# A change to a kernel

A Trainium2 kernel in Tile. Each change is traced through the code before it is run; then its result is given, and at the end why.

## The inputs

From the reference program:

~~~python
D_MODEL = 1024
BATCH = 1
SEQ = 1024
DEPTH = 1
N_META = 16
SB_HEADS = 8
SB_HEAD_DIM = 64
SB_WIDTH = SB_HEADS * SB_HEAD_DIM
SB_BLOCK = 128
GDN_HEADS = 4
GDN_HEAD_DIM = 128
GDN_WIDTH = GDN_HEADS * GDN_HEAD_DIM
GDN_CHUNK = 64
CONV_WIDTH = 4
MIX_WIDTH = SB_WIDTH + GDN_WIDTH
IN_WIDTH = 3 * SB_WIDTH + 4 * GDN_WIDTH + 2 * GDN_HEADS
N_GROUPS = 4
EXPERTS_PER_GROUP = 8
N_EXPERTS = N_GROUPS * EXPERTS_PER_GROUP
TOP_K = 2
D_EXPERT = 256
LN_EPS = 1e-5
RMS_EPS = 1e-6
DEEPNORM_ALPHA = float((2 * DEPTH) ** 0.25)
DEEPNORM_BETA = float((8 * DEPTH) ** -0.25)
kernel_name = "hymba_stickbreak_gdn_hmoe_deepnorm"
_first_inputs = setup_inputs
_narrow_inputs = setup_inputs
~~~

The reference program's inputs, by name, type and shape:

~~~text
x: float32 [1, 1024, 1024]
meta_tokens: float32 [16, 1024]
ln_in_g: float32 [1024]
ln_in_b: float32 [1024]
w_in: float32 [1, 1024, 3592]
conv_w: float32 [1, 4, 1536]
a_log: float32 [1, 4]
dt_bias: float32 [1, 4]
sb_norm_g: float32 [1, 64]
gdn_norm_g: float32 [1, 128]
w_out: float32 [1, 1024, 1024]
ln1_g: float32 [1, 1024]
ln1_b: float32 [1, 1024]
w_group: float32 [1, 1024, 4]
b_group: float32 [1, 4]
w_expert: float32 [1, 1024, 32]
b_expert: float32 [1, 32]
w1: float32 [1, 32, 1024, 256]
w3: float32 [1, 32, 1024, 256]
w2: float32 [1, 32, 256, 1024]
ln2_g: float32 [1, 1024]
ln2_b: float32 [1, 1024]
~~~

## The kernel

This version passes the check below. Parts that the changes do not touch are left out, as marked.

~~~python
from contextlib import ExitStack
import concourse.bass as bass
import concourse.tile as tile
from concourse import mybir
from concourse._compat import with_exitstack
from concourse.masks import make_identity
F32 = mybir.dt.float32
F32R = mybir.dt.float32r
I32 = mybir.dt.int32
AF = mybir.ActivationFunctionType
ALU = mybir.AluOpType
AX = mybir.AxisListType.X
PSUM = bass.MemoryType.PSUM
DRAM = bass.MemoryType.DRAM
P = 128
D = 1024
KT = 8
SEQ = 1024
NT = 8
NM = 16
L = SEQ + NM
HA = 8
DH = 64
HG = 4
NE = 32
# ... lines 26 to 32 stand in the diff
RBF, VBF = 2, 2
# ... lines 34 to 56 stand in the diff
RT = 2
GB = 3 * HA * DH
LN_EPS = 1e-5
RMS_EPS = 1e-6
# ... lines 61 to 67 stand in the diff
ALPHA = float(2.0 ** 0.25)
SCALE = DH ** -0.5
CH = [(0, 348), (348, 346), (694, 346)]
def span(t):
    return (NM, 0) if t == NT else (P, NM + t * P)
class Trunk:
    def __init__(self, ctx, tc, a, out, dump):
        self.ctx, self.tc, self.nc, self.a, self.out, self.dump = ctx, tc, tc.nc, a, out, dump
    def pool(self, name, side, **kw):
        return self.tc.tile_pool(name=name, bufs=1, side=side, reuse_waits="tile", **kw)
    def psum(self, name):
        return self.tc.tile_pool(name=name, bufs=1, space=PSUM, reuse_waits="tile")
    def bcast(self, ap1d, n):
        return bass.AP(tensor=ap1d.tensor, offset=ap1d.offset, ap=[[0, P], [1, n]])
    def split(self, src, hi, lo, eng=None):
        self.nc.scalar.activation(hi, src, AF.Copy)
        (eng or self.nc.vector).tensor_tensor(lo, src, hi.bitcast(F32), op=ALU.subtract)
    def rsqrt_into(self, o, ss, scale, eps):
        n, p = ss.shape[-1], ss.shape[0]
        self.nc.vector.tensor_scalar(o, ss, float(scale), float(eps), op0=ALU.mult, op1=ALU.add)
        self.nc.gpsimd.tensor_tensor(o, o, self.mhalf[:p, :1].to_broadcast([p, n]), op=ALU.pow)
    def ln_stats(self, src, p, eps=LN_EPS, raw=False):
        nc, small = self.nc, self.small
        st = small.tile([P, 2, 6], F32, name="lnst")
        for c in range(2):
            nc.vector.bn_stats(st[:p, c], src[:p, c * 512:(c + 1) * 512])
        mv = small.tile([P, 2], F32, name="lnmv")
        nc.vector.bn_aggr(mv[:p], st[:p].rearrange("p a b -> p (a b)"))
        rs = small.tile([P, 2], F32, name="lnrs")
        self.rsqrt_into(rs[:p, 0:1], mv[:p, 1:2], 1.0, eps)
        if raw:
            return mv, rs
        nc.vector.scalar_tensor_tensor(rs[:p, 1:2], mv[:p, 0:1], -1.0, rs[:p, 0:1],
                                       op0=ALU.mult, op1=ALU.mult)
        return rs
    def ln_apply(self, src, p, rs, xn):
        return self.nc.scalar.activation(xn[:p], src[:p], AF.Identity, bias=rs[:p, 1:2], scale=rs[:p, 0:1])
    def consts(self):
        nc, ctx, tc = self.nc, self.ctx, self.tc
        cst = ctx.enter_context(tc.tile_pool(name="cst", bufs=1))
        self.dram = dram = ctx.enter_context(tc.tile_pool(name="dram", bufs=1, space=DRAM))
        self.small = ctx.enter_context(tc.tile_pool(name="small", bufs=3))
        self.ident = cst.tile([P, P], F32, name="ident")
        make_identity(nc, self.ident)
# ... lines 112 to 117 left out
        self.hscr = dram.tile([SEQ, D], F32, name="hscr")
        self.zgd = dram.tile([SEQ, 512], F32, name="zgd")
        self.kqvd = dram.tile([P, 3 * HG, L], F32, name="kqvd")
        self.qkd = dram.tile([HA, 2, P, L], F32, name="qkd")
# ... lines 122 to 128 stand in the diff
        self.tri = vp.tile([P, P], F32, name="tri")
        nc.gpsimd.affine_select(out=self.tri, in_=self.ones, pattern=[[1, P]], compare_op=ALU.is_ge,
                                fill=0.0, base=0, channel_multiplier=-1)
        self.ba = vp.tile([P, NT + 1, 2 * HG], F32, name="ba")
        nc.gpsimd.memset(self.ba[:, NT, :], 0.0)
        self.rows = {n: vp.tile([P, NT + 1, HG], F32, name=n) for n in
                     ("beta", "g", "gc", "gl", "egc", "ege", "egl", "rk", "rq", "ca", "c1", "c2", "s1", "s2",
                      "t1", "t2", "egn")}
    def route_tiles(self):
        hp = self.ctx.enter_context(self.pool("res", "left"))
        self.gate = hp.tile([P, NT, 2], F32, name="gate")
        self.pose = hp.tile([P, NT, 2], F32, name="pose")
        self.oh = hp.tile([P, NT, 2, NE], F32, name="oh")
        self.val = hp.tile([P, NT], F32, name="val")
# ... lines 143 to 150 left out
    def proj_tok(self, wh, wl, n, t, o, w0=0):
# ... lines 152 to 154 left out
        for kt in range(KT):
# ... lines 156 to 160 left out
    def proj_feat(self, w, c, o):
        nc = self.nc
        wh, wl = w
        c0, n = CH[c]
        for kt in range(KT):
# ... lines 166 to 168 left out
    def load_w(self, wp, src, n, tag, bufs):
        raw = wp.tile([P, KT, n], F32, name=tag + "r", bufs=bufs)
        self.nc.sync.dma_start(raw, src)
        return raw
    def split_w(self, wp, raw, n, tag, bufs):
        wh = wp.tile([P, KT, n], F32R, name=tag + "h", bufs=bufs)
        wl = wp.tile([P, KT, n], F32R, name=tag + "l", bufs=bufs)
# ... lines 176 to 179 left out
    def phase1(self):
# ... lines 181 to 184 left out
        hp = es.enter_context(self.pool("hT", "right"))
# ... lines 186 to 188 left out
        ps = es.enter_context(self.psum("ps1"))
# ... lines 190 to 234 left out
                    tp = ps.tile([P, 4, P], F32, name="tp", bufs=4)
# ... lines 236 to 269 left out
                    tp = ps.tile([P, 4, P], F32, name="tp", bufs=4).rearrange("p a b -> p (a b)")
                    nc.tensor.matmul(tp, self.ones[:1, :], dst[:1, cs], start=True, stop=True)
                    nc.scalar.activation(dst[:, cs], tp, AF.Copy)
            wvs = [[wp.tile([P, KT, 256], F32R, name=f"wv{x}", bufs=2) for x in "hl"] for _ in range(2)]
# ... lines 274 to 343 left out
        al = self.small.tile([P, 2 * HG], F32, name="al", bufs=1)
# ... lines 345 to 357 left out
            pg = ps.tile([P, 4, P], F32, name="tp", bufs=4)
# ... lines 359 to 380 left out
        v, s1, s2 = [r[n][:, :NT] for n in ("rq", "s1", "s2")]
# ... lines 382 to 384 left out
        nc.gpsimd.tensor_tensor(s2, s1, s1, op=ALU.mult)
    def phase1b(self, es, ps):
        nc, tc, a, r, small = self.nc, self.tc, self.a, self.rows, self.small
# ... lines 388 to 390 left out
        raws, ws = {}, {}
# ... lines 392 to 435 left out
        bp, gp = [None], [None]
# ... lines 437 to 450 left out
        pg = ps.tile([P, 4, P], F32, name="tp", bufs=4)
# ... lines 452 to 454 left out
            tk = ps.tile([P, 4, P], F32, name="tp", bufs=4)
            sq = pool.tile([P, P], F32, name="sq", bufs=1)
# ... lines 457 to 466 left out
            pb = ps.tile([P, 4, P], F32, name="tp", bufs=4)
# ... lines 468 to 484 left out
            pk = ps.tile([P, 4, P], F32, name="tp", bufs=4)
            for h in range(HG):
                nc.tensor.matmul(pk[:p, h, :p], kt[:, h, :p], kt[:, h, :p], start=True, stop=True)
            A = bp[0].tile([P, HG, P], F32, name="A", bufs=2)
# ... lines 489 to 495 left out
        def gl(t):
            _, off = span(t)
            kq = ks[t] = gp[0].tile([P, 2 * HG, P], F32, name="kq", bufs=2)
            nc.sync.dma_start(kq, self.kqvd[:, :2 * HG, off:off + P])
        def gbuild(t):
            kq = ks.pop(t)
            pq = ps.tile([P, 4, P], F32, name="tp", bufs=4)
            for h in range(HG):
                nc.tensor.matmul(pq[:, h], kq[:, h], kq[:, HG + h], start=True, stop=True)
            G = gp[0].tile([P, HG, P], F32, name="G", bufs=2)
# ... lines 506 to 511 left out
        bs, fs, gs = ExitStack(), ExitStack(), ExitStack()
# ... lines 513 to 520 left out
        qk, solve, invert, meta = self.qk_stage(ps, ws, prep_load, prep_split, qp)
        def chain():
# ... lines 523 to 557 left out
            yield from invert()
        inv = chain()
        step = [0]
        conv = {s: i for s, (k, i) in enumerate(jobs) if k == "g"}
        for s, (k, i) in enumerate(jobs + [("", 0)] * 2):
            for c, _ in enumerate(cv0(s, i) if k == "g" else qk(s, i) if k == "q" else range(3)):
                step[0] = s
                if s > HG:
                    for _ in range(CA if s <= 2 * HG else CB):
                        next(inv, None)
                if c == 0:
                    if s - 1 in conv:
                        cv1(conv[s - 1])
                        cv2(conv[s - 1])
# ... lines 572 to 578 stand in the diff
    def qk_stage(self, ps, ws, prep_load, prep_split, qp):
        nc, r = self.nc, self.rows
        B = 32
        def qk(i, h):
            hi = qp.tile([P, L], F32R, name="qhi", bufs=1)
            lo = qp.tile([P, L], F32R, name="qlo", bufs=1)
            for c, (c0, n) in enumerate(CH):
                o = ps.tile([P, 512], F32, name="pj", bufs=3)
                self.proj_feat(ws[i], c, o)
                self.split(o[:, :n], hi[:, c0:c0 + n], lo[:, c0:c0 + n])
# ... lines 589 to 592 left out
            eng = nc.scalar if h in QSC else nc.sync
            eng.dma_start(self.qkd[h, 0], hi.bitcast(F32))
            eng.dma_start(self.qkd[h, 1], lo.bitcast(F32))
        def subst(sp, src, p, n, xdst, xtdst):
# ... lines 597 to 604 left out
            for j in range(n - 1):
                m = n - 1 - j
                tv = tmp[:p, :m, :j + 1]
# ... lines 608 to 619 left out
        def levels(lp, w):
# ... lines 621 to 623 left out
            A = lp.tile([P, 8, P], F32, name="Al", bufs=2)
# ... lines 625 to 634 left out
            pp = ps.tile([P, 8, 64], F32, name="tp", bufs=4)
# ... lines 636 to 647 left out
            pz = ps.tile([P, 8, 64], F32, name="tp", bufs=4)
# ... lines 649 to 659 left out
            pp = ps.tile([P, 8, 64], F32, name="tp", bufs=4)
# ... lines 661 to 665 left out
            pz = ps.tile([P, 8, 64], F32, name="tp", bufs=4)
# ... lines 667 to 685 left out
        def uw(lp, t, Z):
            p, _ = span(t)
            kv = kvs.pop(t)
            o = lp.tile([P, 3 * HG, P], F32, name="kuw", bufs=2)
            tk = ps.tile([P, 4, P], F32, name="tp", bufs=4)
            for h in range(HG):
                nc.tensor.transpose(tk[:p, h], kv[:, h, :p], self.ident)
            tv = ps.tile([P, 4, P], F32, name="tp", bufs=4)
# ... lines 694 to 706 left out
                pw = ps.tile([P, 4, P], F32, name="tp", bufs=4)
# ... lines 708 to 710 left out
            pu = ps.tile([P, 4, P], F32, name="tp", bufs=4)
# ... lines 712 to 717 left out
        def invert():
            with self.pool("lev", "right") as lp:
# ... lines 720 to 723 left out
                yield from uw(lp, NT, Zm)
                for w in range(NT // 2):
                    for Z in levels(lp, w):
                        yield
                    for t in (2 * w, 2 * w + 1):
                        if t + 1 < NT:
                            kv_load(lp, t + 1)
                        yield from uw(lp, t, Z[:, t % 2 * HG:(t % 2 + 1) * HG])
        def meta(sp):
            def ld(ab):
# ... lines 734 to 752 stand in the diff
        es, zs, gs_, os_, hs_ = [ExitStack() for _ in range(5)]
        ps = zs.enter_context(self.psum("ps2"))
        ZC, TBC = [Z1], [TB]
        ap = es.enter_context(self.pool("att", "left"))
        self.wos = ExitStack()
        wp = self.wp = self.wos.enter_context(self.pool("wo", "right"))
        wo = {}
        for k in (4, 6):
            w = [wp.tile([P, 4, 512], F32R, name=f"wo{k}{x}") for x in "hl"]
            for i in range(4):
                wo[k + i // 2, i % 2] = [v[:, i] for v in w]
        for s in range(2):
            for k in range(4):
                wo[k, s] = [wp.tile([P, 512], F32R, name="w13" + x, bufs=8) for x in "hl"]
        hp = hs_.enter_context(self.pool("half", "right"))
        gp = gs_.enter_context(self.pool("gdn", "right"))
# ... lines 769 to 781 stand in the diff
            mm = ap.tile([P, WU], F32, name="mm", bufs=MB)
            be = ap.tile([P, WU], F32, name="be", bufs=BB)
            for c0 in range((N - 1) // zc * zc, -1, -zc):
                c1 = min(N, c0 + zc)
# ... lines 786 to 792 stand in the diff
                            for k, st_ in ((kh, True), (kl, False)):
                                nc.tensor.matmul(z[:, s0 - c0:s1 - c0], q, k[:, s0 - b0:s1 - b0],
                                                 start=st_, stop=not st_)
                nc.scalar.activation(mm[:, c0:c1], z[:, :c1 - c0], AF.Sigmoid, scale=-SCALE)
                nc.scalar.activation(be[:, c0:c1], z[:, :c1 - c0], AF.Sigmoid, scale=SCALE)
            for v, fill in ((mm, 1.0), (be, 0.0)):
                for e in (N, ns[0]):
                    nc.gpsimd.affine_select(out=v[:, e - P:e], in_=v[:, e - P:e], pattern=[[-1, P]],
                                            compare_op=ALU.is_gt, fill=fill, base=0, channel_multiplier=1)
            st[h, u] = (mm, be)
        def at_b(h, u):
            mm, be = st[h, u]
# ... lines 805 to 813 left out
        def at_c(h, u):
            mm, be = st.pop((h, u))
            ns = widths(u)
            bl_ = blocks(u)
            wts_ = []
            for g0_ in range(0, len(bl_), 8):
                wt = ap.tile([P, 8, P], F32, name="wt", bufs=WB)
                for g in range(g0_, min(g0_ + 8, len(bl_)), 4):
                    bs = bl_[g:g + 4]
                    tp = ps.tile([P, 4, P], F32, name="tp", bufs=TBC[0])
                    for j, (kb, i) in enumerate(bs):
                        c = ns[0] * i + NM + kb * P
                        nc.tensor.transpose(tp[:, j], be[:, c:c + P], self.ident)
                    nc.scalar.activation(wt[:, g - g0_:g - g0_ + len(bs)], tp[:, :len(bs)], AF.Copy)
                wts_ += [wt[:, j] for j in range(8)]
            tp = ps.tile([P, 4, P], F32, name="tp", bufs=TBC[0])
            for i in range(2):
                nc.tensor.transpose(tp[:NM, i], be[:, ns[0] * i:ns[0] * i + NM], self.ident)
            wm = ap.tile([NM, 2, P], F32, name="wm", bufs=1)
# ... lines 833 to 839 stand in the diff
            hs = slice(h * DH, (h + 1) * DH)
            wt, wm = st.pop((h, u, "w"))
            for i in range(2):
                nc.tensor.matmul(op[i * DH:(i + 1) * DH], vm[:, hs], wm[:, i], start=True, stop=False)
# ... lines 844 to 877 stand in the diff
            nc.sync.dma_start(raw, a["w_out"][:, WK[i // 4] + i // 2 % 2, c:c + 512])
            return raw
        def wo_split(i, raw):
            self.split(raw, *wo[WK[i // 4] + i // 2 % 2, i % 2])
        ch, SS = {}, [None]
        def col(ap2, p):
            return ap2[:p, :, None].to_broadcast([p, HG, P])
        def tg():
            return ps.tile([P, 4, P], F32, name="tg", bufs=TG)
        def g_load(t):
            p, off = span(t)
            c = ch[t] = {}
            c["kuw"] = k = gp.tile([P, 3 * HG, P], F32, name="kuw", bufs=KB)
            ks = slice(HG if t == NT - 1 else 0, (2 if t == NT else 3) * HG)
            nc.sync.dma_start(k[:p, ks], self.kud[:p, t, ks])
            c["ke"], c["u"], c["w"] = [k[:, i * HG:(i + 1) * HG] for i in range(3)]
            if t == NT:
                return
            c["q"] = gp.tile([P, HG, P], F32, name="q", bufs=2)
# ... lines 897 to 903 stand in the diff
            if t == NT:
                c["v"] = c["u"]
                return
# ... lines 907 to 909 left out
            c["v"] = gp.tile([P, HG, P], F32, name="v", bufs=2)
            nc.vector.tensor_tensor(c["v"], pv, c["u"], op=ALU.add)
# ... lines 912 to 936 left out
                nc.tensor.matmul(po[:, h], c["G"][:, h], c["v"][:, h], start=True, stop=True)
            nc.vector.tensor_tensor(c["o"], po, c["o"], op=ALU.add)
        def g4(t):
# ... lines 940 to 943 left out
            sq = gp.tile([P, HG, P], F32, name="mg", bufs=1)
# ... lines 945 to 947 left out
            nc.vector.tensor_tensor(f, f, r["s2"][:, t], op=ALU.mult)
            self.rsqrt_into(f, f, 1.0 / P, RMS_EPS)
            nc.vector.tensor_tensor(f, f, r["s1"][:, t], op=ALU.mult)
            mg = gp.tile([P, HG, P], F32, name="mg", bufs=1).rearrange("p h d -> p (h d)")
            mv = mg.rearrange("p (h d) -> p h d", h=HG)
            nc.gpsimd.tensor_tensor(mv, o1, col(f, P), op=ALU.mult)
            nc.gpsimd.tensor_tensor(mg, mg, c["zg"], op=ALU.mult)
# ... lines 955 to 971 left out
        F = 512
        self.h1d = self.dram.tile([SEQ, D], F32, name="h1d")
        self.res = self.dram.tile([SEQ, D], F32, name="res")
# ... lines 975 to 982 left out
        nc.gpsimd.memset(acc, 0.0)
        T = [dict() for _ in range(NT)]
        gdone = [0]
# ... lines 986 to 992 stand in the diff
            O["wr"] = op.tile([P, KT, 36], F32, name="wr")
            O["br"] = op.tile([P, 36], F32, name="br")
            O["triS"] = op.tile([P, P], F32, name="triS")
# ... lines 996 to 1000 left out
            nc.sync.dma_start(O["g1"], self.bcast(a["ln1_g"], D))
            nc.sync.dma_start(O["b1"], self.bcast(a["ln1_b"], D))
            nc.sync.dma_start(O["wr"], a["w_r"])
            nc.sync.dma_start(O["br"], self.bcast(a["b_r"], 36))
# ... lines 1005 to 1008 left out
            O["wg"] = op.tile([P, KT, 36], F32, name="wg")
        def fold():
            O["cg"] = cg = O["op"].tile([P, 2, 36], F32, name="cg")
            gb, wg = O["gb"], O["wg"]
            nc.gpsimd.tensor_tensor(wg, O["wr"], gb[:, 0, :, None].to_broadcast([P, KT, 36]), op=ALU.mult)
            pc = ps.tile([P, 4, P], F32, name=TQ[0], bufs=TQ[1])
            for kt in range(KT):
                nc.tensor.matmul(pc[:, 0, :36], ones, wg[:, kt], start=(kt == 0), stop=(kt == KT - 1))
            for kt in range(KT):
                nc.tensor.matmul(pc[:, 1, :36], gb[:, 1, kt:kt + 1].to_broadcast([P, P]), O["wr"][:, kt],
                                 start=(kt == 0), stop=(kt == KT - 1))
            nc.vector.tensor_copy(cg, pc[:, :2, :36])
            nc.vector.tensor_tensor(cg[:, 1], cg[:, 1], O["br"], op=ALU.add)
        def ht_load(t):
            T[t]["ht"] = ht = hp.tile([P, D], F32, name="ht", bufs=HB)
            nc.sync.dma_start(ht, self.hscr[t * P:(t + 1) * P, :])
# ... lines 1025 to 1098 stand in the diff
                tp = ps.tile([P, 4, P], F32, name=TQ[0], bufs=TQ[1])
                for j in range(4):
                    kt = g * 4 + j
# ... lines 1102 to 1116 stand in the diff
            n = t1 - t0
            ts = slice(t0, t1)
            rp = O["op"]
            def tl(name, *shape):
                return rp.tile([P, RT] + list(shape), F32, name=name, bufs=3 if name == "fm" else 1)[:, :n]
            def bc(ap2, k):
                return ap2[:, :, None].to_broadcast([P, n, k])
# ... lines 1124 to 1137 left out
            lg = O["lg"][:, ts]
# ... lines 1139 to 1162 left out
            for t in range(n):
                for k in range(2):
                    nc.vector.tensor_tensor(oh[:, t0 + t, k].rearrange("p (g e) -> p g e", g=4),
                                            oh4[:, t, :, None].to_broadcast([P, 4, 8]),
                                            oe[k][:, t:t + 1, :].to_broadcast([P, 4, 8]), op=ALU.mult)
            ohs, rv = O["ohs"], O["rv"]
            nc.vector.tensor_tensor(ohs[:, ts], oh[:, ts, 0], oh[:, ts, 1], op=ALU.add)
# ... lines 1170 to 1172 left out
            nc.vector.tensor_reduce(sx, ex, axis=AX, op=ALU.add)
            nc.vector.tensor_scalar(sx, sx, ALPHA, None, op0=ALU.mult)
            nc.vector.reciprocal(sx, sx)
            nc.vector.tensor_tensor(gate[:, ts], gate[:, ts], bc(sx, 2), op=ALU.mult)
            for i, v in ((0, val[:, ts, None, None].to_broadcast([P, n, 2, NE])),
                         (1, gate[:, ts, :, None].to_broadcast([P, n, 2, NE]))):
                nc.vector.tensor_tensor(rv[:, ts, :, i], oh[:, ts], v, op=ALU.mult)
# ... lines 1180 to 1186 stand in the diff
                nc.tensor.matmul(ppv[:, t + 1:], ones, ohs[:, t0 + t:t0 + t + 1].to_broadcast([P, n - 1 - t, NE]),
                                 start=False, stop=False)
            nc.tensor.matmul(ppv, ones, cum[:, None, :].to_broadcast([P, n, NE]), start=False, stop=True)
            px = O["op"].tile([P, PX, 2, NE], F32, name="px", bufs=1)[:, :n]
            nc.vector.tensor_tensor(px, oh[:, ts], ppv[:, :, None, :].to_broadcast([P, n, 2, NE]), op=ALU.mult)
# ... lines 1192 to 1198 stand in the diff
                    nc.vector.tensor_scalar(ohp, slots, pose[:, t, k:k + 1], None, op0=ALU.is_equal)
# ... lines 1200 to 1224 stand in the diff
                pre(s)
                with tc.high_priority(offset=AO):
                    if 0 <= s - 3 < N:
                        at_d(*units[s - 3])
                    if 0 <= s - 2 < N:
                        at_c(*units[s - 2])
                    if AB and 0 <= s - 1 < N:
                        at_b(*units[s - 1])
                    if AB and s < N:
                        at_a(*units[s])
                mid(s)
                with tc.high_priority(offset=AO):
                    if not AB and 0 <= s - 1 < N:
                        at_b(*units[s - 1])
# ... lines 1239 to 1281 stand in the diff
        ps = zs2.enter_context(self.psum("ps4"))
        TQ[:] = ["tq", 3, "o", 4]
# ... lines 1284 to 1306 stand in the diff
        nc.vector.tensor_scalar(n1, pn[:, :NE], 127.0, None, op0=ALU.add)
        nc.vector.tensor_scalar(n1, n1, 7, None, op0=ALU.logical_shift_right)
        nc.vector.tensor_scalar(self.nx, n1, -1.0, 0.0, op0=ALU.add, op1=ALU.max)
        nc.vector.tensor_tensor_scan(self.ob, self.nx, self.nx, 0.0, op0=ALU.add, op1=ALU.bypass)
# ... lines 1311 to 1316 stand in the diff
    def load_raw(self, n=1, eng=None):
        order = [(0, 0), (0, 1)] + [w for e in range(1, NE) for w in ((e, 0), (e, 1), (e - 1, 2))] + [(NE - 1, 2)]
        for _ in range(n):
            i = len(self.raws)
            if i == 3 * NE:
                return
            j = i % (RA + RB + 4 + RC) - 4
            if j < 0:
                raw = self.wp.tile([P, 4, 512], F32, name=f"wo{8 + j // 2 * 2}{'hl'[j % 2]}")
            else:
                k = 0 if j < RA else 1 if j < RA + RB else 2
                raw = self.rawp[k].tile([P, 4, 512], F32, name="raw", bufs=(RA, RB, RC)[k])
            e, c = order[len(self.raws)]
            (eng or self.nc.sync).dma_start(raw, self.a["w13"][e][:, c * 4:c * 4 + 4] if c < 2 else self.a["w2"][e])
            self.raws[e, c] = raw
    def split_k(self, raws, ks, pieces, pool=(), last=False):
        nc = self.nc
        for k in ks:
            raw = raws[k // 4][:, k % 4]
            if k in NAT:
                pieces[k] = raw
                continue
            pl, w = (self.wp, ("w13", 8)) if k < KT or last else (self.mp, ("w2", 4))
            wh, wl = [pl.tile([P, 512], F32R, name=w[0] + x, bufs=w[1]) for x in "hl"]
            nc.scalar.activation(wh, raw, AF.Copy)
            (nc.gpsimd if k in pool else nc.vector).tensor_tensor(wl, raw, wh.bitcast(F32), op=ALU.subtract)
            pieces[k] = (wh, wl)
    def raws_of(self, e):
        return [self.raws.get((e, c)) for c in range(3)]
# ... lines 1346 to 1350 left out
    def phase4(self):
        nc, a, tc = self.nc, self.a, self.tc
        F = 512
# ... lines 1354 to 1358 left out
        ps = pss.enter_context(self.psum("ps4"))
# ... lines 1360 to 1364 left out
        def loads(w13, w2):
            raws = []
            for s in range(3):
                raw = self.rawp[0].tile([P, 4, F], F32, name="raw", bufs=RA)
                nc.sync.dma_start(raw, w13[:, s * 4:s * 4 + 4] if s < 2 else w2)
                raws.append(raw)
            return raws
# ... lines 1372 to 1375 left out
        def xpose(x):
            tps = []
            for g in range(2):
                tp = ps.tile([P, 4, P], F32, name="tp", bufs=2)
                for j in range(4):
                    kt = g * 4 + j
# ... lines 1382 to 1416 left out
            al = mp.tile([P, 2, P], F32R, name="al", bufs=1)
# ... lines 1418 to 1423 left out
                py = ps.tile([P, F], F32, name="py", bufs=3)
# ... lines 1425 to 1500 left out
        ys.append([fp.tile([P, D], F32R, name=f"y{x}") for x in "hl"])
# ... lines 1502 to 1510 left out
        sq = mp.tile([P, KT, P], F32R, name="xh", bufs=1).rearrange("p a b -> p (a b)")
# ... lines 1512 to 1541 left out
            pa = ps.tile([P, 512], F32, name="py", bufs=3)
# ... lines 1543 to 1582 left out
        st = [fp.tile([P, 4], F32, name=f"st{t}") for t in range(NT)]
        rs = [fp.tile([P, 2], F32, name=f"rs{t}") for t in range(NT)]
# ... lines 1585 to 1669 left out
~~~

## The check

Each version is built for the chip and then run in the instruction-level simulator with its race detector on. The run must end, and the outputs must be finite and agree with the reference within bounds. A version can fail by a data race, a semaphore race, a deadlock, NaN or inf, wrong values, a read of memory that it has not written, or a refusal by the build. The simulator fills memory that was never written with NaN and refuses most reads of bytes that still belong to an earlier tile. Tile gives a tile its slot at its first write; tiles of one tag take their slots in the order in which the code first writes them, while other ready work may be reordered; a deadlock over slots is found when the kernel is built.

## Change 1, to the kernel above

~~~diff
--- before.py
+++ after.py
@@ -26,7 +26,6 @@
 DE = 256
 NTH = NT * HG
 WK = (4, 6, 0, 2)
-U1 = 24
 XTB = 6
 DVF = (0, 1)
 WVP, LX, LX2, GD = ((0, 1),), 1, 3, 1
@@ -34,23 +33,16 @@
 TV, TO = (4, 6, 7), (0, 0.75, 1.25, 2.5, 3.25, 4, 4.75)
 TA = (0, 1, 2, 3, 4, 5, 6, 7)
 SP0 = 0
-PX, CH_ = 6, 4
-H0, HG_, GS = 10, (1, 2), (3, 1)
+PX = 2
+PS, PN = 14, (3, 5)
 XB2, MH = 2, 2
 RX = 1
-SPH = (0, 2, 4, 6, 6, 8, 8)
-SEQ3 = "A1 L4 b04 B1 L4 H5 A9 a46 L3 G3 b46 H6 p0 G9 B9 a67 p1 |0 O2 O1 H7 O9 p2 R3 b68 p5"
 XN = 3
 YB = 2
-SPK = (0, 1, 2, 3, 4, 5, 6, 7)
-SPK1 = ()
 NAT = (6, 7)
 HB, WS = 3, 2
-PGN = (1, 1, 1, 3, 3, 3, 3, 3, 3, 3, 3)
 TB2 = 2
 TG, Z1 = 2, 512
-Q1 = 6 * P
-G2 = 3
 WU = 2 * NM + 15 * P
 MB, BB, WB, TB = 2, 2, 2, 3
 RA, RB, RC = 5, 6, 2
@@ -61,7 +53,6 @@
 CA, CB = 2, 2
 SCR = 2048
 GQ = 1
-LH = ((), (0, 1))
 QSC = (7,)
 KB = 2
 AO, AB = 100, 0
@@ -122,7 +113,6 @@
         self.Ad = dram.tile([P, NTH, P], F32, name="Ad")
         self.Gd = dram.tile([P, NTH, P], F32, name="Gd")
         self.kud = dram.tile([P, NT + 1, 3 * HG, P], F32, name="kud")
-        self.mixa = [dram.tile([Q1, n], F32, name=f"mixa{i}") for i, n in enumerate((384, 128))]
         self.mixg = dram.tile([SEQ, 512], F32, name="mixg")
         self.route_tiles()
         vp = self.vp = self.stack_v.enter_context(self.pool("attv", "left"))
@@ -572,7 +562,7 @@
             if s == 3 * HG + 3:
                 self.aqk = self.stack_v.enter_context(self.pool("aqk", "left"))
                 self.qk = {}
-                self.load_h(0, 0, Q1)
+                self.load_h(0, 0)
         for _ in inv:
             pass
         xs.close()
@@ -734,19 +724,19 @@
                 nc.sync.dma_start(ab[:HG], self.md[0])
             yield from subst(sp, ld, HG, NM, None, self.md[1].rearrange("h i c -> h (i c)"))
         return qk, solve, invert, meta
-    def load_h(self, h, q0, nq):
+    def load_h(self, h, u):
         nc = self.nc
-        nk = NM + q0 + nq
-        qk = self.aqk.tile([P, Q1 + 2 * (NM + Q1)], F32R, name="qk", bufs=2)
+        nq, nk, q0 = 2 * P, NM + (2 * u + 2) * P, NM + 2 * u * P
+        qk = self.aqk.tile([P, 2 * P + 2 * L], F32R, name="qk", bufs=2)
         qs, kh, kl = qk[:, :nq], qk[:, nq:nq + nk], qk[:, nq + nk:nq + 2 * nk]
         for s in range(2):
             hs = slice(s * DH, (s + 1) * DH)
-            nc.sync.dma_start(qs[hs].bitcast(F32), self.qkd[h, s, 0:DH, NM + q0:NM + q0 + nq])
+            nc.sync.dma_start(qs[hs].bitcast(F32), self.qkd[h, s, 0:DH, q0:q0 + nq])
         for s in range(2):
             hs = slice(s * DH, (s + 1) * DH)
             last = nc.sync.dma_start(qk[hs, nq:nq + 2 * nk].rearrange("p (s n) -> p s n", s=2).bitcast(F32),
                                      self.qkd[h, :, DH:, :nk].rearrange("s p n -> p s n"))
-        self.qk[h, q0] = (qs, kh, kl)
+        self.qk[h, u] = (qs, kh, kl)
         return last
     def phase2(self):
         nc, tc, a, r, small = self.nc, self.tc, self.a, self.rows, self.small
@@ -769,13 +759,12 @@
         gs = ap.tile([P, DH], F32, name="gs")
         nc.sync.dma_start(gs, self.bcast(a["sb_norm_g"], DH))
         vt, vm = self.vt, self.vm
-        qk, st, pvs = self.qk, {}, {}
+        qk, st, pvs, MS, adone = self.qk, {}, {}, {}, [0]
         load_h = self.load_h
         def widths(u):
             return [NM + P * (2 * u + 1 + i) for i in range(2)]
         def at_a(h, u):
-            q0 = 0 if 2 * u * P < Q1 else Q1
-            qs, kh, kl = qk[h, q0]
+            qs, kh, kl = qk.pop((h, u))
             zc = ZC[0]
             ns = widths(u)
             N = sum(ns)
@@ -786,7 +775,7 @@
                 z = ps.tile([P, zc], F32, name="z", bufs=2)
                 for i in (1, 0):
                     b0 = ns[0] * i
-                    q = qs[:, (2 * u + i) * P - q0:(2 * u + i + 1) * P - q0]
+                    q = qs[:, i * P:(i + 1) * P]
                     for lo in range(c0, c1, 512):
                         s0, s1 = max(lo, b0), min(lo + 512, c1, b0 + ns[i])
                         if s0 < s1:
@@ -833,7 +822,7 @@
             nc.scalar.activation(wm, tp[:NM, :2], AF.Copy)
             st[h, u, "w"] = (wts_, wm)
         def at_d(h, u):
-            j = u if u < 3 else h % 4
+            j = h % 4
             if j == 0:
                 pvs[0] = ps.tile([P, 4, P], F32, name="pv", bufs=1)
             op = pvs[0][:, j]
@@ -844,34 +833,28 @@
             for (kb, i), w in zip(blocks(u), wt):
                 nc.tensor.matmul(op[i * DH:(i + 1) * DH], vt[:, kb, hs], w,
                                  start=False, stop=(kb == 2 * u + i))
-            if u < 3 and j == 2:
-                at_e(3)
-                m, c = (0, h * DH) if h < 6 else (1, (h - 6) * DH)
-                nc.sync.dma_start(self.mixa[m].rearrange("(t p) c -> p t c", p=P)[:, :, c:c + DH], st["mo"])
-            elif j == 3:
-                at_e(4, h // 4)
-        def at_e(n, g=None):
+            if j == 3:
+                at_e(u, h // 4)
+        def at_e(u, g):
+            if g == 0:
+                MS[u] = [ap.tile([P, 512], F32, name=f"ms{i}", bufs=2) for i in range(2)]
             os_ = ap.tile([P, 4, P], F32, name="os")
-            nc.scalar.activation(os_[:, :n], pvs[0][:, :n], AF.Copy)
+            nc.scalar.activation(os_, pvs[0], AF.Copy)
             tp = ps.tile([P, 4, P], F32, name="tp", bufs=TBC[0])
-            for u in range(n):
-                nc.tensor.transpose(tp[:, u], os_[:, u], self.ident)
-            tv = tp[:, :n].rearrange("p u (i d) -> p (u i) d", d=DH)
-            sq = ap.tile([P, 4, P], F32, name="os").rearrange("p u (i d) -> p (u i) d", d=DH)[:, :2 * n]
+            for j in range(4):
+                nc.tensor.transpose(tp[:, j], os_[:, j], self.ident)
+            tv = tp.rearrange("p u (i d) -> p (u i) d", d=DH)
+            sq = ap.tile([P, 4, P], F32, name="os").rearrange("p u (i d) -> p (u i) d", d=DH)
             nc.scalar.activation(sq, tv, AF.Square)
-            rs = small.tile([P, NT], F32, name="ars")[:, :2 * n]
+            rs = small.tile([P, NT], F32, name="ars")
             nc.vector.tensor_reduce(rs, sq, axis=AX, op=ALU.add)
             self.rsqrt_into(rs, rs, 1.0 / DH, RMS_EPS)
-            nc.vector.tensor_tensor(sq, tv, rs[:, :, None].to_broadcast([P, 2 * n, DH]), op=ALU.mult)
-            if g is None:
-                nc.gpsimd.tensor_tensor(sq, sq, gs[:, None, :].to_broadcast([P, 2 * n, DH]), op=ALU.mult)
-                st["mo"] = sq
-                return
+            nc.vector.tensor_tensor(sq, tv, rs[:, :, None].to_broadcast([P, NT, DH]), op=ALU.mult)
             for i in range(2):
-                eng = nc.gpsimd if i else nc.vector
-                eng.tensor_tensor(O["ms"][i][:, g * 256:(g + 1) * 256].rearrange("p (h d) -> p h d", d=DH),
-                                  sq.rearrange("p (h i) d -> p h i d", i=2)[:, :, i],
-                                  gs[:, None, :].to_broadcast([P, 4, DH]), op=ALU.mult)
+                nc.vector.tensor_tensor(MS[u][i][:, g * 256:(g + 1) * 256].rearrange("p (h d) -> p h d", d=DH),
+                                        sq.rearrange("p (h i) d -> p h i d", i=2)[:, :, i],
+                                        gs[:, None, :].to_broadcast([P, 4, DH]), op=ALU.mult)
+            adone[0] = 2 * u + g + 1
         def wo_load(i):
             raw = hp.tile([P, 512], F32, name="wst", bufs=1)
             c = i % 2 * 512
@@ -897,7 +880,7 @@
             nc.sync.dma_start(c["q"], self.kqvd[:, HG:2 * HG, off:off + p])
             c["G"] = gp.tile([P, HG, P], F32, name="G", bufs=2)
             nc.sync.dma_start(c["G"], self.Gd[:, t * HG:(t + 1) * HG, :])
-            c["zg"] = gp.tile([P, 512], F32, name="zg", bufs=2)
+            c["zg"] = gp.tile([P, 512], F32, name="zg", bufs=1)
             nc.sync.dma_start(c["zg"], self.zgd[t * P:(t + 1) * P, :])
         def g1(t):
             c, S = ch[t], SS[0]
@@ -986,7 +969,6 @@
         O, TQ = {}, ["tp", TB, "tg", TG]
         def open_out():
             op = O["op"] = os_.enter_context(self.pool("outp", "right"))
-            O["ms"] = [op.tile([P, 512], F32, name=f"ms{i}") for i in range(2)]
             O["lg"] = op.tile([P, NT, 36], F32, name="lg")
             O["g1"] = op.tile([P, D], F32, name="g1")
             O["b1"] = op.tile([P, D], F32, name="b1")
@@ -1025,74 +1007,108 @@
         def mix_load(t):
             T[t]["mg"] = mg = hp.tile([P, 512], F32, name="mxg", bufs=XB2)
             nc.sync.dma_start(mg, self.mixg[t * P:(t + 1) * P, :])
-        def mix_split(t, mx):
-            m = [hp.tile([P, 4, P], F32R, name=f"m{x}", bufs=MH) for x in "hl"]
+        def mix_split(parts):
+            n = sum(j1 - j0 for _, j0, j1 in parts)
+            m = [hp.tile([P, 4, P], F32R, name=f"m{x}", bufs=MH)[:, :n] for x in "hl"]
             tp = ps.tile([P, 4, P], F32, name=TQ[0], bufs=TQ[1])
-            for j in range(4):
-                nc.tensor.transpose(tp[:, j], mx[:, j * P:(j + 1) * P], self.ident)
-            self.split(tp, *m)
-            T[t]["m"] = m
-        def omm(t, s, k0, al):
-            ht, (mh, ml) = T[t]["ht"], T[t]["m"]
+            i = 0
+            for mx, j0, j1 in parts:
+                for j in range(j0, j1):
+                    nc.tensor.transpose(tp[:, i], mx[:, j * P:(j + 1) * P], self.ident)
+                    i += 1
+            self.split(tp[:, :n], *m)
+            return m
+        def omm(t, s, terms, al):
+            ht = T[t]["ht"]
             o = ps.tile([P, 4, P], F32, name=TQ[2], bufs=TQ[3]).rearrange("p a b -> p (a b)")
             ns = slice(s * F, (s + 1) * F)
-            for j in range(4):
-                wh, wl = wo[k0 + j, s]
-                nc.tensor.matmul(o, mh[:, j], wh, start=(j == 0), stop=False)
+            for i, (k, (mh, ml), j) in enumerate(terms):
+                wh, wl = wo[k, s]
+                nc.tensor.matmul(o, mh[:, j], wh, start=(i == 0), stop=False)
                 nc.tensor.matmul(o, mh[:, j], wl, start=False, stop=False)
-                nc.tensor.matmul(o, ml[:, j], wh, start=False, stop=(j == 3))
+                nc.tensor.matmul(o, ml[:, j], wh, start=False, stop=(i == len(terms) - 1))
             nc.vector.scalar_tensor_tensor(ht[:, ns], ht[:, ns], al, o, op0=ALU.mult, op1=ALU.add)
-        def hgen():
-            while gdone[0] < 1:
-                yield
-            mix_load(0)
-            ht_load(0)
-            for t in range(NT):
-                mix_split(t, T[t]["mg"])
-                yield
-                omm(t, 0, 4, ALPHA)
-                if t + 1 < NT:
-                    while gdone[0] < t + 2:
-                        yield
-                    mix_load(t + 1)
-                    ht_load(t + 1)
-                yield
-                omm(t, 1, 4, ALPHA)
-                nc.sync.dma_start(self.hscr[t * P:(t + 1) * P, :], T[t]["ht"])
-                yield
-        def s0(t):
-            ht_load(t)
-            if t < 6:
-                ma = O["op"].tile([P, 512], F32, name="mxa", bufs=1)
-                nc.sync.dma_start(ma[:, :384], self.mixa[0][t * P:(t + 1) * P, :])
-                nc.sync.dma_start(ma[:, 384:], self.mixa[1][t * P:(t + 1) * P, :])
-            else:
-                ma = O["ms"][t - 6]
-            yield
-            mix_split(t, ma)
-        def s1(t):
-            c = T[t]
-            ht = c["ht"]
-            for s in range(2):
-                omm(t, s, 0, 1.0)
-                yield
-            if t < 6:
-                rs = self.ln_stats(ht, P)
-                self.ln_apply(ht, P, rs, ht)
-                for v, w in ((O["g1"], ALU.mult), (O["b1"], ALU.add)):
-                    nc.vector.tensor_tensor(ht, ht, v, op=w)
-            else:
-                c["st"] = mv, rs = self.ln_stats(ht, P, raw=True)
-                yield
-                nc.vector.scalar_tensor_tensor(rs[:, 1:2], mv[:, 0:1], -1.0, rs[:, 0:1], op0=ALU.mult, op1=ALU.mult)
-                self.ln_apply(ht, P, rs, ht)
-                for v, w in ((O["g1"], ALU.mult), (O["b1"], ALU.add)):
-                    for h in range(2):
-                        (nc.gpsimd if h in LH[t - 6] else nc.vector).tensor_tensor(
-                            ht[:, h * F:(h + 1) * F], ht[:, h * F:(h + 1) * F], v[:, h * F:(h + 1) * F], op=w)
+        def norm1(t):
+            ht = T[t]["ht"]
+            mv, rs = T[t]["st"]
+            for h in range(2):
+                ns = slice(h * F, (h + 1) * F)
+                nc.vector.scalar_tensor_tensor(ht[:, ns], ht[:, ns], mv[:, 0:1], O["g1"][:, ns],
+                                               op0=ALU.subtract, op1=ALU.mult)
+            for h in range(2):
+                ns = slice(h * F, (h + 1) * F)
+                nc.vector.scalar_tensor_tensor(ht[:, ns], ht[:, ns], rs[:, 0:1], O["b1"][:, ns],
+                                               op0=ALU.mult, op1=ALU.add)
             nc.sync.dma_start(self.h1d[t * P:(t + 1) * P, :], ht)
             nc.sync.dma_start(self.res[t * P:(t + 1) * P, :], ht)
-        def s2(t):
+        def ogen(t):
+            u, i = t // 2, t % 2
+            mg = mix_split([(T[t]["mg"], 0, 4)])
+            yield
+            terms = [(4 + j, mg, j) for j in range(4)]
+            if t >= 4:
+                for s in range(2):
+                    omm(t, s, terms, ALPHA)
+                    yield
+                return
+            ma = mix_split([(MS[u][i], 0, 4)])
+            yield
+            for s in range(2):
+                omm(t, s, terms + [(j, ma, j) for j in range(4)], ALPHA)
+                yield
+            yield from fin1(t)
+        def fin1(t):
+            T[t]["st"] = self.ln_stats(T[t]["ht"], P, raw=True)
+            norm1(t)
+            yield
+            s2(t)
+            nc.vector.tensor_tensor(O["lg"][:, t], T[t]["pl"], O["br"], op=ALU.add)
+            yield
+        def hgen():
+            def loads(t):
+                ht_load(t)
+                mix_load(t)
+            loads(0)
+            for t in range(NT):
+                u = t // 2
+                if t + 1 < NT:
+                    loads(t + 1)
+                while t < 4 and adone[0] < 2 * u + 2:
+                    yield
+                yield from ogen(t)
+                if t >= 4:
+                    nc.sync.dma_start(self.hscr[t * P:(t + 1) * P, :], T[t]["ht"])
+                elif t % 2:
+                    choose(t - 1, t + 1)
+                    yield
+                    place(t - 1, t + 1)
+                    yield
+            self.load_raw(4)
+            for t in (4, 5):
+                ht_load(t)
+            while adone[0] < 6:
+                yield
+            for t in (4, 5):
+                ma = mix_split([(MS[2][t - 4], 0, 4)])
+                yield
+                for s in range(2):
+                    omm(t, s, [(j, ma, j) for j in range(4)], 1.0)
+                    yield
+                yield from fin1(t)
+            choose(4, 6)
+            yield
+            for t in (6, 7):
+                ht_load(t)
+            place(4, 6)
+            yield
+            while adone[0] < 7:
+                yield
+            ma = mix_split([(MS[3][i], 0, 2) for i in range(2)])
+            for t in (6, 7):
+                for s in range(2):
+                    omm(t, s, [(j, ma, 2 * (t - 6) + j) for j in range(2)], 1.0)
+                yield
+        def s2(t, w="wr"):
             h1 = T[t]["ht"]
             hT = O["op"].tile([P, KT, P], F32, name="h1T", bufs=1)
             for g in range(2):
@@ -1102,15 +1118,13 @@
                     nc.tensor.transpose(tp[:, j], h1[:, kt * P:(kt + 1) * P], self.ident)
                 nc.scalar.activation(hT[:, g * 4:g * 4 + 4], tp, AF.Copy)
             pl = ps.tile([P, 4, P], F32, name=TQ[0], bufs=TQ[1])[:, 0, :36]
-            st = T[t].get("st")
             for kt in range(KT):
-                nc.tensor.matmul(pl, hT[:, kt], O["wg" if st else "wr"][:, kt], start=(kt == 0), stop=(kt == KT - 1))
-            if st is None:
-                nc.vector.tensor_tensor(O["lg"][:, t], pl, O["br"], op=ALU.add)
-                return
-            mv, rs = st
+                nc.tensor.matmul(pl, hT[:, kt], O[w][:, kt], start=(kt == 0), stop=(kt == KT - 1))
+            T[t]["pl"] = pl
+        def s3(t):
+            mv, rs = T[t]["st"]
             lg, cg = O["lg"][:, t], O["cg"]
-            nc.vector.scalar_tensor_tensor(lg, cg[:, 0], mv[:, 0:1], pl, op0=ALU.mult, op1=ALU.subtract)
+            nc.vector.scalar_tensor_tensor(lg, cg[:, 0], mv[:, 0:1], T[t]["pl"], op0=ALU.mult, op1=ALU.subtract)
             nc.vector.tensor_scalar(rs[:, 1:2], rs[:, 0:1], -1.0, None, op0=ALU.mult)
             nc.vector.scalar_tensor_tensor(lg, lg, rs[:, 1:2], cg[:, 1], op0=ALU.mult, op1=ALU.add)
         def choose(t0, t1, hook=lambda i: None):
@@ -1180,7 +1194,7 @@
         def place(t0, t1):
             n, ts = t1 - t0, slice(t0, t1)
             ohs, rv = O["ohs"], O["rv"]
-            pp = ps.tile([P, 4, P], F32, name="rq", bufs=1).rearrange("p a b -> p (a b)")[:, :n * NE]
+            pp = ps.tile([P, 4, P], F32, name=TQ[0], bufs=TQ[1]).rearrange("p a b -> p (a b)")[:, :n * NE]
             nc.tensor.matmul(pp, O["triS"], ohs[:, ts].rearrange("p t e -> p (t e)"), start=True, stop=False)
             ppv = pp.rearrange("p (t e) -> p t e", e=NE)
             for t in range(n - 1):
@@ -1192,7 +1206,7 @@
             nc.vector.tensor_reduce(pose[:, ts], px, axis=AX, op=ALU.add)
             for t in range(t0, t1):
                 nc.vector.tensor_tensor(cum, cum, ohs[:, t], op=ALU.add)
-            pa = ps.tile([P, 4, P], F32, name="rq", bufs=1)[:, 0, :2 * NE]
+            pa = ps.tile([P, 4, P], F32, name=TQ[0], bufs=TQ[1])[:, 0, :2 * NE]
             for t in range(t0, t1):
                 for k in range(2):
                     ohp = O["op"].tile([P, P], F32, name="ohp", bufs=4)
@@ -1200,25 +1214,9 @@
                     nc.tensor.matmul(pa, ohp, rv[:, t, k].rearrange("p a e -> p (a e)"),
                                      start=(t == t0 and k == 0), stop=(t == t1 - 1 and k == 1))
             nc.vector.tensor_tensor(acc, acc, pa, op=ALU.add)
-        units = [(h, u) for h in range(HA) for u in range(3)] + [(h, 3) for h in range(HA)]
+        units = [(h, u) for u in range(4) for h in range(HA)]
         gen = gseq()
         zs2 = ExitStack()
-        def p3gen():
-            z = s0(0)
-            next(z)
-            for t in range(6):
-                for _ in z:
-                    pass
-                yield
-                z = s0(t + 1)
-                if t < 5:
-                    next(z)
-                yield from s1(t)
-                if t >= 1:
-                    s2(t - 1)
-                    if t % 2 == 0 and t <= CH_:
-                        choose(t - 2, t)
-                yield
         def att(units, pre, mid):
             N = len(units)
             for s in range(N + 3):
@@ -1239,43 +1237,30 @@
                     if not AB and s < N:
                         at_a(*units[s])
         wraw = [None]
-        def pre1(s):
-            if s < U1 and s % 3 == 1:
-                h = s // 3 + 1
-                wraw[0] = load_h(h, 0, Q1) if h < HA else load_h(0, Q1, SEQ - Q1)
+        def pre(s):
+            if s + 1 < len(units):
+                wraw[0] = load_h(*units[s + 1])
             i = s - WS
             if 0 < i <= 16:
                 wo_split(i - 1, wraw[1])
             if 0 <= i < 16:
                 with tc.issue_after(wraw[0].ins):
                     wraw[1:] = [wo_load(i)]
-        def mid1(s):
-            for _ in range(GS[0] if s < G2 else GS[1]):
+        hg = hgen()
+        self.raws = {}
+        def mid(s):
+            for _ in range(2):
                 if next(gen, 0) == 0 and "op" not in O:
                     gs_.close()
                     open_out()
-        pg = p3gen()
-        def pre(s):
-            pre1(s)
-            if s >= U1 and s + 1 - U1 < HA:
-                load_h(s + 1 - U1, Q1, SEQ - Q1)
-        hg = hgen()
-        self.raws = {}
-        def mid(s):
-            mid1(s)
-            if s >= H0:
-                for _ in range(HG_[0] if s < U1 else HG_[1]):
-                    if next(hg, 0) == 0 and not self.raws:
-                        self.load_raw(4)
-            if "op" in O and "cg" not in O:
-                fold()
-            if s >= U1 + 3:
-                for _ in range(PGN[s - U1]):
-                    next(pg, None)
+                    fold()
+            if s >= PS and "op" in O:
+                for _ in range(PN[s >= 3 * HA]):
+                    next(hg, None)
         att(units, pre, mid)
-        for g in (hg, pg):
-            for _ in g:
-                pass
+        for _ in hg:
+            pass
+        ma = mix_split([(MS[3][i], 2, 4) for i in range(2)])
         es.close()
         self.stack_v.close()
         zs.close()
@@ -1284,23 +1269,31 @@
         self.rawp = [self.ctx.enter_context(self.pool("rawa", "left"))]
         self.rb = ExitStack()
         self.rawp.append(self.rb.enter_context(self.pool("rawb", "left")))
-        def run(gen, n=99):
-            for _ in range(n):
-                next(gen, None)
-        n67 = [s0(6), s0(7)]
-        o67 = [s1(6), s1(7)]
         self.man, self.pcs0 = ExitStack(), {}
-        def split(i):
-            self.split_k(self.raws_of(0), range(SPH[i], SPH[i + 1]), self.pcs0, SPK)
-        steps = {"L": self.load_raw,
-                 "A": lambda n: run(n67[0], n), "B": lambda n: run(n67[1], n),
-                 "G": lambda n: run(o67[0], n), "O": lambda n: run(o67[1], n), "H": s2, "p": split,
-                 "a": choose, "b": place, "R": lambda n: choose(7, 8, lambda i: split(n + i)),
-                 "|": lambda n: self.man.enter_context(tc.manual_schedule())}
-        for w in SEQ3.split():
-            steps[w[0]](*[int(x) for x in w[1:]])
+        self.man.enter_context(tc.manual_schedule())
+        def split(k0, k1):
+            self.split_k(self.raws_of(0), range(k0, k1), self.pcs0)
+        self.load_raw(11)
+        split(0, 1)
+        for t in (6, 7):
+            st = [small.tile([P, 2, 6], F32, name="lnst"), small.tile([P, 2], F32, name="lnmv"),
+                  small.tile([P, 2], F32, name="lnrs")]
+            T[t]["st"] = st[1:]
+            for s in range(2):
+                omm(t, s, [(2 + j, ma, 2 * (t - 6) + j) for j in range(2)], 1.0)
+                nc.vector.bn_stats(st[0][:, s], T[t]["ht"][:, s * F:(s + 1) * F])
+            nc.vector.bn_aggr(st[1], st[0].rearrange("p a b -> p (a b)"))
+            self.rsqrt_into(st[2][:, 0:1], st[1][:, 1:2], 1.0, LN_EPS)
+            if t == 6:
+                split(1, 2)
+            s2(t, "wg")
+            norm1(t)
+            s3(t)
+        choose(6, 8)
+        place(6, 8)
         self.index(acc[:, :NE], NE, self.ix)
         nc.vector.tensor_copy(self.gsl, acc[:, NE:])
+        split(2, 6)
         pn = ps.tile([P, 4, P], F32, name=TQ[0], bufs=TQ[1])[:, 0]
         nc.tensor.matmul(pn[:, :NE], ones, cum, start=True, stop=True)
         n1 = small.tile([P, NE], I32, name="n1", bufs=1)
@@ -1311,6 +1304,7 @@
         nc.vector.tensor_copy(self.nov, self.ob[:1, NE - 1:])
         nc.vector.tensor_tensor(self.ob, self.ob, self.nx, op=ALU.subtract)
         self.dump("nov", self.nov)
+        split(6, 8)
         os_.close()
         hs_.close()
         zs2.close()
~~~

### Trace

1. The hunks, in order.
 - Constants: `U1`, `Q1`, `G2`, `H0`, `GS`, `PGN`, `SEQ3` and others go; `PX` 6→2; `PS, PN = 14, (3, 5)` arrive.
 - DRAM `mixa` goes.
 - `load_h(h, u)`: per-unit q/k tile, tag `qk`, bufs 2.
 - `at_a`, `at_d`, `at_e`: index by unit; results go to `MS[u]`, tags `ms0`/`ms1`, bufs 2, pool `att`; `adone` counts.
 - `zg` bufs 2→1.
 - `O["ms"]` goes.
 - `mix_split`, `omm`, `norm1`, `ogen`, `fin1`, `hgen`, `s2`, `s3`: output projection over a list of terms, with router logits.
 - `place`: PSUM tag `rq` becomes `TQ[0]`.
 - `units` become u-major; `pre` and `mid` are rewritten, two `gen` steps per s and `fold()` at opening.
 - Tail: straight code under `manual_schedule`, with `split(0,1)`, `(1,2)`, `(2,6)`, `(6,8)`.

2. `load_h`. For u=3, nq=256 and nk=16+1024=1040, so 256+2080=2336 columns; the tile has 256+2·1040=2336, and the old one had 768+2·784=2336. The q range ends at 16+768+256=1040=L. `at_a` takes `qs[:, i*P:(i+1)*P]`, inside 256. Unit s+1 is loaded in `pre(s)` and takes the slot of unit s-1, whose `at_a` was traced in step s-1. Keys match: `(0,0)` is loaded in phase 1b. Closed.

3. PSUM. ps2: `z` 2, `tp` 3, `pv` 1, `tg` 2, making 8 banks; `place` now shares `tp`. ps4: `tq` 3 and `o` 4, making 7. In `s2`, `pl` is read soon after, so a slot frees. Closed.

4. Attention results. With AB=0, unit s gets `at_d` in step s+3. `at_e(0,1)` falls at s=10, `at_e(1,1)` at s=18, `at_e(2,0)` at s=22, `at_e(2,1)` at s=26, `at_e(3,0)` at s=30. Transposed column blocks are head-major with (i d) inside, so `MS[u][i][:, g*256:...]` puts head h at h·64. `hgen` waits for `adone >= 2u+2` at t<4, for 6 before t=4,5 and for 7 before the first half of t=6,7. Writers precede readers here. Closed for values.

5. When does `hgen` start? `mid` needs `s >= 14` and `"op" in O`, and `op` opens when `gen` is exhausted. The body of `gseq` is left out, but the passing code bounds it. There, `mid1` makes 3 calls at s=0,1,2 and 1 from s=3 on, so 9+25=34 calls through s=27. At s=27 it runs `next(pg, None)`, whose `s0(0)` uses `O["op"].tile(...)`; `op` therefore exists by call 34. `gseq` itself is unchanged. The new code makes 2 calls per step, so call 34 is the second one of s=16. Thus `op` opens no later than s=16, and `hgen` starts at s=14, 15 or 16, in the same `mid`.

6. The `MS` slots, with the latest start s=16. One t<4 takes 6 yields, and a pair with `choose` and `place` takes 14. `MS[0]` is last read at call 8, by s=18, before `MS[2]` is written at s=22. `MS[1]` is last read at call 22, by s=23 (24 calls), before `MS[3]` at s=30. No circular wait on slots. Closed.

7. Are the weights ready when `omm` runs? In the old code `hgen` read only `wo[4..7, s]`, from s=10, and `wo[0..3, s]` were read only by `s1` from s=27. Now `ogen(t)` at t<4 reads all eight k: `omm(t, s, terms + [(j, ma, j) for j in range(4)], ALPHA)`. The writes come from `pre`: `i = s - WS`, `if 0 < i <= 16: wo_split(i - 1, wraw[1])`, with WS=2. So `wo_split(n)` is traced at s=n+3. By `WK = (4, 6, 0, 2)` the target is `wo[WK[n//4] + n//2 % 2, n % 2]`:
 - n=8: `wo[0,0]`, s=11;
 - n=10: `wo[1,0]`, s=13;
 - n=12: `wo[2,0]`, s=15;
 - n=14: `wo[3,0]`, s=17;
 - n=15: `wo[3,1]`, s=18.

8. The first calls of `hgen`. Call 1 loads and does `mix_split` of `mg`; `adone` is already 2. Call 2 does `mix_split` of `MS[0][0]`. Call 3 runs `omm(0, 0, ...)`, whose last term is k=3: `wh, wl = wo[3, 0]`. `PN[0]` is 3, so all three calls fall in the starting step. At the latest start, s=16, `pre(16)` has just done `wo_split(13)`, which is `wo[2,1]`; `wo[3,0]` gets its first write in `pre(17)`. At a start of s=14, `wo[2,0]` is missing too. The matmuls on `wh` and `wl` are thus traced before any instruction writes those tiles.

9. Does anything repair that? Tile derives dependencies from access history, so a later write becomes a write after the read, not a producer of it. The tile also has no slot before its first write. No other line writes a `w13` tile before this, and the `issue_after` edge only delays weight loads behind q/k loads. A start at s=18 would have met the last split; `PS` is 14. The read before write holds on every schedule.

10. The remaining places. `zg` with one slot makes the next load wait for `g4`; its consumers' own loads come earlier, and the unseen `gseq` order leaves nothing shown against it. `att` gains 8 KiB while `gdn` loses 2 KiB and `outp` about 7 KiB; the total cannot be formed. In the tail, `load_raw(4)` reuses `wo4`/`wo6` after t=7's last use of k=4..7, and `split(2,6)` comes after the last reads of k=2,3. `norm1` gives (x−mean)·g1·rs+b1, and `s3` gives rs·(pl−mean·cg0)+cg1. These close.

11. Weighing. The attention reindexing, banks and tail hold up. The certain fault is `omm(0, 0)` reading `wo[3,0]` (perhaps `wo[2,0]` too) before `wo_split` has written it. The forecast is a read of never-written tile memory, possibly already objected to at build, and otherwise NaN from the simulator's fill.

Verdict before the run: it reads memory that it has not written, or goes out of bounds (chance of passing: 5 in 100).

### Result

The version read memory that it had not written, or went out of bounds.

~~~text
RuntimeError: Attempt to read data for sbuf tensor w13h_4793 (id: 401) accessed memory that's potentially conflicting with
  - hTl_127 (line 177, id: 44)
~~~

## Trying a fix

Steps 7 to 9 found this fault. `w13h_4793` (id 401) carries the tag `w13h`, that of `wo[0..3, s]`; its unwritten bytes still count as those of `hTl_127` (id 44, line 177). `PS` must be 18, the step whose `pre` traces `wo_split(15)`.

~~~diff
--- before.py
+++ after.py
@@ -35,5 +35,5 @@
 SP0 = 0
 PX = 2
-PS, PN = 14, (3, 5)
+PS, PN = 18, (3, 5)
 XB2, MH = 2, 2
 RX = 1
~~~

Every weight split now precedes the first `omm`. Reads of `MS[0]` end at call 8 in s=20, before `MS[2]` at s=22; those of `MS[1]` end at call 22 in s=24, before `MS[3]` at s=30. Call 54, the last with work, falls at s=31. No pool grows. The risks left are a changed schedule and a fault in the output path or tail that the first one hid. Chance of passing: 80 in 100.

The patched version passed the check.

The run confirms that the read is gone and that nothing behind it fails the check; the patched version was not run on a chip. This is a cure: the splits are traced first. `hgen` starts two to four steps later. "`PS` must be 18" is false: at 17, `pre(17)` writes `wo[3,0]` before call 3, and `pre(18)` writes `wo[3,1]` before call 4 (a start at 17 was not run).

## Why change 1 failed

The deciding rule is from the code and message: a read traced before its tile's first write has no producer to wait for. A chip would multiply leftover bytes (not run). Before the change, `hgen` read only k=4..7; k=0..3 were first read from s=27, after the last split at s=18, so the pace of one split per step did no harm.

The trace in hindsight. Steps 7 and 8 decided it. Step 5's bound of 34 calls recounts correctly (9+25) although the body of `gseq` is left out.

Step 8, "`adone` is already 2", is false: `at_e(1,0)` runs for unit 11 at s=14, so it is 3; the condition passes either way. Step 11, "otherwise NaN from the simulator's fill", is false: the simulator refused the read because the bytes conflict with `hTl`.

Step 7 says that the old `hgen` read `wo[4..7, s]` from s=10; it made one call per step there and its first call did at most a `mix_split`, so the first read fell at s=11 at the earliest. Step 10 places `load_raw(4)` in the tail; it stands in `hgen`, after the loop over t, and the tail calls `load_raw(11)`. The order that step 10 gives, after the last use of k=4..7, holds.

The `zg` order and the space total in step 10 rested on left-out lines; the patched version keeps both and passes.

To carry over. When a change makes a generator consume tiles earlier in a software schedule, compare the step at which each tile is first written with the earliest and latest step of its first read. Where both fall in one step, the order of the calls inside the step decides.
